# A change to a kernel

A Trainium2 kernel in raw Bass. Each change is traced through the code before it is run; then its result is given, and at the end why.

## The inputs

From the reference program:

~~~python
D_MODEL = 1024
BATCH = 1
SEQ = 256
DEPTH = 2
DEC_BATCH = 8
DEC_SEQ = 4
PAST_LEN = 2048
PAGE_SIZE = 128
GLA_HEADS = 4
GLA_DK = D_MODEL // 2
GLA_DV = D_MODEL
GLA_HDK = GLA_DK // GLA_HEADS
GLA_HDV = GLA_DV // GLA_HEADS
GLA_GATE_RANK = 16
GLA_TAU = 16.0
GLA_CHUNK = 64
GLA_SPLITS = [GLA_DK, 2 * GLA_DK, 2 * GLA_DK + GLA_DV, 2 * GLA_DK + 2 * GLA_DV]
GLA_IN = 2 * GLA_DK + 2 * GLA_DV + GLA_GATE_RANK
D_RNN = 1280
RG_BLOCKS = 8
RG_BLOCK = D_RNN // RG_BLOCKS
CONV_W = 4
RG_C = 8.0
PEER_HEADS = 8
PEER_NKEYS = 128
PEER_N = PEER_NKEYS * PEER_NKEYS
PEER_DQ = 256
PEER_DHALF = PEER_DQ // 2
PEER_TOPK = 16
PEER_TOKEN_BLOCK = 256
EPS = 1e-6
N_GLA = (DEPTH + 1) // 2
N_RG = DEPTH // 2
kernel_name = 'hybrid_gla_rglru_peer_step'
~~~

The reference program's inputs, by name, type and shape:

~~~text
x_prompt: float32 [1, 256, 1024]
x_sample: float32 [8, 4, 1024]
c_prompt: float32 [1, 1024]
c_sample: float32 [8, 1024]
state_gla: float32 [1, 8, 4, 128, 256]
state_rglru_h: float32 [1, 8, 1280]
state_rglru_conv: float32 [1, 8, 3, 1280]
ada_w: float32 [2, 1024, 6144]
ada_b: float32 [2, 6144]
norm_mix_g: float32 [2, 1024]
norm_ffn_g: float32 [2, 1024]
gla_w_in: float32 [1, 1024, 3088]
gla_w_gate2: float32 [1, 16, 512]
gla_b_gate: float32 [1, 512]
gla_onorm_g: float32 [1, 256]
gla_w_out: float32 [1, 1024, 1024]
rg_w_in: float32 [1, 1024, 2560]
rg_conv_w: float32 [1, 4, 1280]
rg_conv_b: float32 [1, 1280]
rg_w_a: float32 [1, 8, 160, 160]
rg_b_a: float32 [1, 1280]
rg_w_x: float32 [1, 8, 160, 160]
rg_b_x: float32 [1, 1280]
rg_lambda: float32 [1, 1280]
rg_w_out: float32 [1, 1280, 1024]
peer_w_q: float32 [2, 1024, 2048]
peer_sub_keys: float32 [2, 8, 2, 128, 128]
peer_u: float32 [2, 16384, 1024]
peer_v: float32 [2, 16384, 1024]
final_norm_g: float32 [1024]
~~~

## The kernel

This version passes the check below. Parts that the changes do not touch are left out, as marked.

~~~python
from contextlib import ExitStack
import concourse.bass as bass
from concourse import mybir
F32 = mybir.dt.float32
F32R = mybir.dt.float32r
U32 = mybir.dt.uint32
F16 = mybir.dt.float16
ALU = mybir.AluOpType
ACT = mybir.ActivationFunctionType
AX_X = mybir.AxisListType.X
P = 128
D = 1024
KD = D // P
SEQ = 256
NB, NT = 8, 4
T = SEQ + NB * NT
NSEQ = 1 + NB
EPS = 1e-6
HEADS, HDV = 4, 256
CH = 64
# ... lines 21 to 24 left out
RT = DR // P
PH, TOPK, NKEY = 8, 16, 128
SLOTS = PH * TOPK
TOKS = 4
LATE = SEQ // TOKS
# ... lines 30 to 92 left out
STREAM, SPLIT, LOWS, BANKED, RAW = {}, {}, {}, {}, {}
# ... lines 94 to 109 left out
def build_step(nc, xt, ct, par, con, ada, gla_in, w_lr, w_gate2, gla_out, wq, keys, u_tab, u_rows, v_tab, rg_in, gates,
               rg_out, rg_tail, gla_state, h_state, conv_state,
               y_out, gla_p_out, gla_s_out, h_out, conv_p_out, conv_s_out):
    with ExitStack() as ctx:
        def sb(name, shape, dt=F32):
            return ctx.enter_context(nc.sbuf_tensor(name, shape, dt))
        def sem(name):
            return ctx.enter_context(nc.semaphore(name))
        hid_split = sb("hid_split", [P, 2 * KD, T], F32R)
        hid_hi, hid_lo = hid_split[:, 0:KD, :], hid_split[:, KD:2 * KD, :]
# ... lines 120 to 134 left out
        arena = sb("arena", [P, NKEY * T])
# ... lines 136 to 185 left out
        xb = area(0, RT, T)
        yb = area(2880, RT, T)
        xc = area(5760, RT, T)
        g_r = area(8640, RT, T)
        g_i = area(11520, RT, T)
        av = area(14400, RT, T)
        mult = xb
# ... lines 193 to 195 left out
        tail = area(18160, 2, D)
# ... lines 197 to 199 left out
        HALF = RT // 2
# ... lines 201 to 225 left out
        def v_turned(kk):
            return pu[:, kk % 4, kk // 4 * SEQ:kk // 4 * SEQ + SEQ]
        v_tok_out = area(4096, 4, 512)
        def pcol(name, a=0, b=None):
            lo, hi = PAR_COLS[name]
            return parm[:, lo + a:hi if b is None else lo + b]
# ... lines 232 to 235 left out
        pu = ctx.enter_context(nc.psum_tensor("pu", [P, 4, 512], F32))
        pm = ctx.enter_context(nc.psum_tensor("pm", [P, 4, 512], F32))
# ... lines 238 to 262 left out
        split_used = sem("split_used")
# ... lines 264 to 271 left out
        smp_own = sem("smp_own")
        smp_ready = sem("smp_ready")
        smp_low = sem("smp_low")
        u_gelu = sem("u_gelu")
        u_prod = sem("u_prod")
        x_out = sem("x_out")
        x_back = sem("x_back")
# ... lines 279 to 284 stand in the diff
        v_evac_vec = sem("v_evac_vec")
        v_turn = sem("v_turn")
        s_mix = sem("s_mix")
        xs_ready = sem("xs_ready")
        picked_in = [sem(f"picked_in{b}") for b in range(GRING)]
        ids_ready = sem("ids_ready")
        hrep_ready = sem("hrep_ready")
# ... lines 292 to 313 left out
        (rg_side, conv_vec, conv_own, conv_ready, tanh_ready, exp_a_ready, sqrt_ready, sp_ready, gelu_y, lame_ready, hs_ready,
         gate_evac, gx_ready, h_ready, hg_pool, hg_ready) = [
            sem(n) for n in ("rg_side", "conv_vec", "conv_own", "conv_ready", "tanh_ready", "exp_a_ready", "sqrt_ready",
                             "sp_ready", "gelu_y", "lame_ready", "hs_ready", "gate_evac", "gx_ready", "h_ready", "hg_pool",
# ... lines 318 to 324 left out
        LOW_BEFORE = {"gla_in": 0, "gla_out": KD, "wq0": 2 * KD, "rg_in": 3 * KD, "rg_out": 4 * KD, "wq1": 5 * KD}
        HIGH_BEFORE = {"gla_in": 0, "gla_out": KD + 1, "wq0": 2 * KD + 2, "rg_in": 3 * KD + 3, "rg_out": 4 * KD + 4,
                       "wq1": 5 * KD + 4}
# ... lines 328 to 333 left out
        NORM_OF = {0: "gla_in", 1: "wq0", 2: "rg_in", 3: "wq1"}
        srcs = {"gla_out": gla_out,
                "wq0": wq[0], "wq1": wq[1], "rg_out": rg_out}
# ... lines 337 to 370 left out
        def _(sp_):
            def gap_load(g, first, last):
                for kk in range(first, last):
# ... lines 374 to 493 left out
        def _(pool):
# ... lines 495 to 500 left out
            def norm_samples(n, lay, j_shift):
# ... lines 502 to 517 left out
                pool.tensor_tensor(hid_lo[:, :, SEQ:T], hid[:, :, SEQ:T], hid_hi[:, :, SEQ:T].bitcast(F32),
                                   ALU.subtract).then_inc(smp_low, 1)
            def peer_pool(lay):
                m0, g0 = SPLIT[f"uv{lay}"], lay * LATE
# ... lines 522 to 529 left out
                def early_low(i, s, slot):
                    pool.wait_ge(hi_done, i * RING + (m0 + s + 1))
# ... lines 532 to 552 left out
                def late_low(i, c, slot):
                    pool.wait_ge(hi_done, i * 4 + (m0 + EARLY + c + 1))
# ... lines 555 to 564 left out
            for b in range(STATES_FIRST, NB):
                pool.wait_ge(split_used, SPLIT["gla_in"] + STATES_AFTER * (b - STATES_FIRST) + 2)
# ... lines 567 to 595 left out
            pool.dma_start(tail, rg_tail).then_inc(rg_side, 16)
            fold_squares(2)
            norm_samples(2, 1, 0)
            def tap_w(tap):
                return pcol("conv_w")[:, tap * RT:(tap + 1) * RT].unsqueeze(2).unsqueeze(3).to_broadcast([P, RT, NB, NT])
# ... lines 601 to 605 left out
            pool.tensor_copy(xs[:, :, :, 3:7], samples(xb)).then_inc(conv_own, 1)
# ... lines 607 to 617 left out
            pool.tensor_copy(cp_out, xb[:, :, SEQ - 3:SEQ]).then_inc(conv_own, 1)
            pool.wait_ge(conv_vec, 1)
            pool.tensor_tensor(samples(xc), samples(xc), tap_s, ALU.add).then_inc(conv_ready, 1)
# ... lines 621 to 624 left out
            for o in range(RT):
                pool.wait_ge(gate_evac, RT + o + 1)
                pool.tensor_tensor(g_i[:, o, :], g_i[:, o, :], xc[:, o, :], ALU.mult).then_inc(gx_ready, 1)
            pool.wait_ge(gelu_y, 1)
            pool.wait_ge(h_ready, 1)
            for o in range(HG_POOL):
                pool.tensor_tensor(yb[:, o, :], yb[:, o, :], g_r[:, o, :], ALU.mult).then_inc(hg_pool, 1)
            pool.wait_ge(hs_ready, 1)
            pool.dma_start(h_out, hl_out).then_inc(outs_done, 16)
            fold_squares(3)
            pool.wait_ge(split_used, SPLIT["wq1"])
            pool.dma_start(key, keys[1]).then_inc(key_in, 16)
            norm_samples(3, 1, 3)
            peer_pool(1)
            pool.wait_ge(w_ready, 2 * NKEY)
            pool.memset(ones, 1.0).then_inc(ones_set, 1)
            fold_squares(4)
            pool.wait_ge(outs_done, 16 * 3)
            pool.wait_ge(gla_p_done, 16)
            pool.wait_ge(st_out, 16 * NB)
        @block.scalar
        def _(act):
            own = [0]
            def link(ins):
                own[0] += 1
                ins.then_inc(act_own, 1)
                act.wait_ge(act_own, own[0])
# ... lines 652 to 666 left out
            def ada_bias(g, turned):
                act.wait_ge(ada_tr, 2 * g + 2)
                for kk in range(KD):
                    at = kk % 2 * P + kk // 2 * 32
                    o = ADA_ORDER[g]
                    last = act.activation(mod[:, o // 6, o % 6, kk, :], turned[:, at:at + NSEQ], ACT.Identity,
                                          bias=pcol("ada_b", o * KD + kk, o * KD + kk + 1))
# ... lines 674 to 684 left out
            def project(name, dest, after, gaps):
                total, m0, n0 = counts[name], SPLIT[name], STREAM[name]
                gap_half(gaps[0], 0)
                def group(i, first, halves=0):
                    for s in range(2 if first else 0, 4):
                        act.wait_ge(split_used, i * 4 + (m0 + s - 1))
                        if not (first and s < 2):
                            act.activation(dest[:, i * 4 + (s - 2), :], pu[:, (s - 2) % 4, 0:T], ACT.Copy).then_inc(pu_evac, 1)
# ... lines 693 to 700 left out
                for s in range(2):
                    act.wait_ge(split_used, m0 + total - 1 + s)
                    act.activation(dest[:, total - 2 + s, :], pu[:, 2 + s, 0:T], ACT.Copy).then_inc(pu_evac, 1)
                    slot, full = u_load(after, s)
                    high(slot, s, full)
            def next_high(n, c):
                m, n0 = SPLIT[NORM_OF[n]], STREAM[NORM_OF[n]]
                if m + c >= 2:
                    act.wait_ge(split_used, m + c - 1)
# ... lines 710 to 714 left out
            def root_table(out=mean[:, T - 1:T]):
                act.activation(out, pcol("final_g", 0, 1), ACT.Abs_reciprocal_sqrt)
            def norm_root(n):
# ... lines 718 to 720 left out
                act.activation(root, pm[:, 0, 0:T], ACT.Abs_reciprocal_sqrt, scale=1.0 / D,
                               bias=eps[:, 0:1]).then_inc(root_ready, 1)
# ... lines 723 to 726 left out
            def norm_high(n, lay, j_shift):
                for kk in range(KD):
                    if kk == (1 if n else 2):
                        act.wait_ge(smp_ready, n + 1)
                        act.activation(hid_hi[:, :, SEQ:T], hid[:, :, SEQ:T], ACT.Copy).then_inc(hh_ready, 1)
                    act.wait_ge(hid_ready, n * KD + kk + 1)
                    act.activation(hid_hi[:, kk, 0:SEQ], hid[:, kk, 0:SEQ], ACT.Identity,
                                   bias=mod[:, lay, j_shift, kk, 0:1]).then_inc(hh_ready, 1)
            def out_ahead(name):
                for c in range(2):
                    act.wait_ge(split_used, SPLIT[name] + c - 1)
                    high(c, c, (STREAM[name] // RING + 1) * 16)
            def project_out(name, n):
                m0, n0 = SPLIT[name], STREAM[name]
                for c in range(2, KD):
                    act.wait_ge(split_used, m0 + c - 1)
                    high(c % 4, c % 2, (n0 // RING + 1 + c // 4) * 16)
                    if name == "rg_out" and c == 2:
# ... lines 745 to 751 left out
            def peer(lay):
# ... lines 753 to 767 left out
                m0, g0 = SPLIT[name], lay * LATE
                full0 = (STREAM[name] // RING + 1) * 16
                def gelu(tile, s):
                    act.activation(acts[:, bass.ds(tile, 1), :], pu[:, s % 4, 0:SEQ].unsqueeze(1),
                                   ACT.Gelu_apprx_tanh).then_inc(pu_evac, 1)
                def gelu_in_place(s):
                    act.activation(pu[:, s % 4, 0:SEQ], pu[:, s % 4, 0:SEQ], ACT.Gelu_apprx_tanh).then_inc(u_gelu, 1)
# ... lines 775 to 778 left out
                def u_early(c):
                    if c >= 2:
                        act.wait_ge(split_used, m0 + c - 1)
# ... lines 782 to 786 left out
                def times_high(i, c):
# ... lines 788 to 790 left out
                    for t in range(TOKS):
                        last = act.activation(oh_w[:, 0, t, :], oh_eq[:, t, :], ACT.Copy,
                                              scale=sel_w[:, bass.ds(i * 16 + (c * TOKS + t), 1)])
                    last.then_inc(oh_hi_ready, 1)
                def late_start():
                    for c in range(2):
                        act.wait_ge(split_used, m0 + EARLY + c - 1)
# ... lines 798 to 803 left out
                def u_late(i, c):
                    times_high(i, c + 1)
                    act.wait_ge(split_used, i * 4 + (m0 + EARLY + c + 1))
                    gelu_in_place(c)
                    high((c + 2) % 4, c % 2, i * 16 + (full0 + EARLY * 4 + (c + 2) // 4 * 16))
                def weight_high(tile, s):
                    act.activation(hid_lo[:, s % 4, 0:SEQ].unsqueeze(1), acts[:, bass.ds(tile, 1), :], ACT.Copy).then_inc(wh_ready, 1)
                def v_step(c):
                    act.wait_ge(split_used, m0 + NKEY + c - 1)
# ... lines 813 to 827 left out
                def sample_step(c):
# ... lines 829 to 835 left out
                    for n in MIX_SCALE_AT.get(c, ()):
# ... lines 837 to 839 left out
                        act.activation(src if n else mix_acc, src, ACT.Identity,
                                       scale=pick_wa[:, n:n + 1]).then_inc(scaled_ready, 1)
# ... lines 842 to 857 left out
                for c in range(NKEY):
                    v_step(c)
                    sample_step(c)
                    if lay == 0 and c == 119:
                        act.activation(sp[:, 1, :], pcol("lam"), ACT.Abs).then_inc(lame_ready, 1)
                        act.wait_ge(lame_ready, 1)
                        act.activation(sp[:, 1, :], sp[:, 1, :], ACT.Exp, scale=-1.0).then_inc(lame_ready, 1)
# ... lines 865 to 874 left out
            ada_half(0, 0, pu[:, ADA_BANK[0], :])
            norm_root(0)
            ada_half(0, 1, pu[:, ADA_BANK[0], :])
            for half in range(2):
                ada_half(1, half, pu[:, ADA_BANK[1], :])
# ... lines 880 to 894 left out
            def gate_step(j):
# ... lines 896 to 898 left out
                if j == 6:
                    act.wait_ge(z_ready, 1)
                    for h in range(HEADS):
                        last = act.activation(e_pos[:, h, :], pm[:, h, 0:T], ACT.Abs, bias=pcol("b_gate", h, h + 1))
                    last.then_inc(absz_ready, 1)
                if j == 7:
                    act.wait_ge(absz_ready, 1)
                    link(act.activation(e_neg, e_pos, ACT.Exp, scale=-1.0))
                if j == 8:
                    act.activation(e_neg, e_neg, ACT.Ln, bias=1.0).then_inc(log_ready, 1)
                if j == 11:
                    act.wait_ge(cum_ready, 1)
                    act.activation(e_pos, decay, ACT.Exp, scale=1.0 / TAU).then_inc(exps_ready, 1)
                if j == 12:
                    act.wait_ge(dend_ready, 1)
                    act.activation(k_end, k_end, ACT.Exp, scale=1.0 / TAU).then_inc(edend_ready, 1)
                if j == 13:
                    act.activation(e_neg, decay, ACT.Exp, scale=-1.0 / TAU).then_inc(exps_ready, 1)
            def out_tile(t):
                act.wait_ge(split_used, SPLIT["gla_in"] + t + 1)
                act.activation(proj[:, t, :], pu[:, t % 2, 0:T], ACT.Copy if t < 16 else ACT.Silu).then_inc(pu_evac, 1)
            for j in range(24):
# ... lines 921 to 924 left out
                if j in MIX_ROW:
                    g, half = MIX_ROW[j]
                    ada_half(g, half, pu[:, ADA_BANK[g], :])
# ... lines 928 to 932 left out
                if j == 20:
                    o_copy(1)
                    act.wait_ge(os_ready, 1)
                    act.activation(o_sq[NCH], pu[:, 3, 0:HDV], ACT.Square)
                    act.activation(o_s, pu[:, 3, 0:HDV], ACT.Copy).then_inc(os_evac, 1)
                if j == 21:
                    o_copy(2)
                if j == 22:
# ... lines 941 to 945 left out
                    for n in range(2 * NCH + 1):
                        part = o_s if n == 2 * NCH else o_tok[n // 2][:, n % 2 * HDV:n % 2 * HDV + HDV]
                        act.activation(part, part, ACT.Identity, scale=o_root[:, n:n + 1]).then_inc(osc_ready, 1)
            m_out = SPLIT["gla_out"]
            out_tile(22)
            act.wait_ge(split_used, m_out - 1)
            high(0, 0, (STREAM["gla_out"] // RING + 1) * 16)
            out_tile(23)
            act.wait_ge(split_used, m_out)
            for kk in range(KD):
                if kk == 3:
                    act.wait_ge(og_ready, KD + 2)
                    act.activation(hid_hi[:, :, SEQ:T], gt[:, :, SEQ:T], ACT.Copy).then_inc(hh_ready, 1)
                act.wait_ge(og_ready, OG_AT[kk] + 1)
                act.activation(hid_hi[:, kk, 0:SEQ], gt[:, kk, 0:SEQ], ACT.Copy).then_inc(hh_ready, 1)
# ... lines 961 to 966 left out
                next_high(2, c)
            for kk in range(KD):
                square(2, kk)
            norm_root(2)
            act.wait_ge(mod_ready, 8)
            norm_high(2, 1, 0)
            gap_half(8, 0)
# ... lines 974 to 979 stand in the diff
                at, full = rg_load("w", c)
                high(at, c % 2, full)
            def sigmoids(gate, dst, bias):
                for o in range(RT):
                    act.wait_ge(gate_used, gate * RT + o + 1)
                    act.activation(dst[:, o, :], pm[:, (gate * RT + o) % 4, 0:T], ACT.Sigmoid,
                                   bias=pcol(bias, o, o + 1)).then_inc(gate_evac, 1)
            def tanhs(first, last):
                for o in range(first, last):
                    act.activation(mult[:, o, :], g_r[:, o, :], ACT.Tanh, scale=sp[:, 7, o:o + 1]).then_inc(tanh_ready, 1)
# ... lines 990 to 993 left out
            sigmoids(0, g_r, "b_a")
# ... lines 995 to 998 left out
            for o in range(RT):
                act.activation(av[:, o, :], g_r[:, o, :], ACT.Exp, scale=sp[:, 8, o:o + 1]).then_inc(exp_a_ready, 1)
            act.wait_ge(tanh_ready, RT)
            for half in range(2):
                tiles = slice(half * HALF, half * HALF + HALF)
# ... lines 1004 to 1009 left out
            act.activation(yb[:, 0:7, :], yb[:, 0:7, :], ACT.Gelu_apprx_tanh).then_inc(gelu_y, 1)
# ... lines 1011 to 1015 left out
            full_out = (STREAM["rg_out"] // RING + 1) * 16
            high(0, 0, full_out)
            rg_evac(19)
            act.wait_ge(split_used, SPLIT["rg_out"])
            for kk in range(KD):
# ... lines 1021 to 1026 left out
                act.activation(hid_hi[:, kk, :], yb[:, kk, :], ACT.Copy).then_inc(hh_ready, 1)
            gap_half(10, 0)
            project_out("rg_out", 3)
# ... lines 1030 to 1037 left out
        def _(pe):
            mm = pe.matmul
            def three(out, cols, kk, r_hi, r_lo, s, n_k, stop=True):
                s2 = s % 2
                mm(out, w_hi[:, s2, cols], r_hi, start=(kk == 0), stop=False)
                mm(out, w_hi[:, s2, cols], r_lo, start=False, stop=False)
                return mm(out, w_lo[:, s2, cols], r_hi, start=False, stop=(stop and kk == n_k - 1))
            def chunk(out, s2):
                for kk in range(KD):
                    last = three(out, slice(kk * P, kk * P + P), kk, hid_hi[:, kk, :], hid_lo[:, kk, :], s2, KD)
                return last
            def square_sum(n, kk):
# ... lines 1050 to 1057 left out
                last = mm(pm[:, 0, 0:T], ones, hid[:, kk, :], start=(kk == 0), stop=(kk == KD - 1))
                if kk == KD - 1:
                    last.then_inc(sum_ready, 1)
            def ada_chunk(a, slot, full, acc):
                kk = a % KD
                pe.wait_ge(raw_full[slot], full)
                for part in range(4):
                    last = mm(acc[32 * part:32 * part + NSEQ, 0:256], cond[:, kk, :], raw[:, slot, part * 256:part * 256 + 256],
                              start=(kk == 0), stop=(kk == KD - 1), skip_group_check=True)
                last.then_inc(raw_used, 1)
            def gap_sums(g):
                pe.wait_ge(gap_in[g], 16 * KD)
                for kk in range(KD):
                    for part in range(4):
                        last = mm(gap_acc(g)[32 * part:32 * part + NSEQ, :], cond[:, kk, :],
# ... lines 1073 to 1078 left out
            def first_sums(g):
                for kk in range(KD):
                    at, acc = g * KD + kk, pu[:, ADA_BANK[g], :]
                    if at % 2 == 0:
                        pe.wait_ge(first_in[at // 2], 16)
                    for part in range(4):
                        last = mm(acc[32 * part:32 * part + NSEQ, 0:256], cond[:, kk, :], first_w[:, at, part * 256:part * 256 + 256],
# ... lines 1086 to 1092 left out
            def turn(g, half):
                ada_turn(g, half, pu[:, ADA_BANK[g], 2 * P:4 * P])
# ... lines 1095 to 1098 left out
            def project(name, norm=None, gaps=()):
# ... lines 1100 to 1105 left out
                def group(i, first):
                    for s in range(4):
                        pe.wait_ge(lo_done, i * 4 + (l0 + s + 1))
                        if not first or u0 + s >= 4:
                            pe.wait_ge(pu_evac, i * 4 + (u0 + s - 3))
                        for kk in range(KD):
                            if first and s == 0 and norm is not None:
                                pe.wait_ge(hl_ready, LOW_BEFORE[name] + kk + 1)
                            last = three(pu[:, s, 0:T], slice(kk * P, kk * P + P), kk, hid_hi[:, kk, :], hid_lo[:, kk, :], s, KD)
                        last.then_inc(split_used, 1)
                        if first and s < 2 * len(gaps):
# ... lines 1117 to 1120 left out
            def peer(lay):
# ... lines 1122 to 1142 left out
                m0, n0, u0, l0, g0 = SPLIT[name], lay * NKEY, BANKED[name], LOWS[name], lay * LATE
# ... lines 1144 to 1156 left out
                def u_low(s, s2):
# ... lines 1158 to 1160 left out
                    last.then_inc(split_used, 1)
                def u_early(i, s, by_pool=True):
                    pe.wait_ge(hi_done, i * 4 + (m0 + s + 1))
# ... lines 1164 to 1170 left out
                def u_late(i, s, first, final=False):
                    pe.wait_ge(hi_done, i * 4 + (m0 + EARLY + s + 1))
# ... lines 1173 to 1220 left out
                def v_four(i, first=False, final=False):
                    for s in range(4):
# ... lines 1223 to 1238 left out
                        last.then_inc(split_used, 1)
# ... lines 1240 to 1325 left out
            def gla_piece(j):
# ... lines 1327 to 1349 left out
                if j == 15:
                    pe.wait_ge(qk_ready, 1)
                    pe.wait_ge(tr_evac, 4)
                    for c2 in range(NCH // 2):
                        for h in range(HEADS):
                            for half in range(2):
                                at = slice((2 * c2 + half) * CH, (2 * c2 + half + 1) * CH)
                                mm(pm[half * CH:half * CH + CH, 0, (c2 * 4 + h) * CH:(c2 * 4 + h + 1) * CH],
                                   k[:, h, at], q[:, h, at], start=True, stop=True)
                    for h in range(HEADS):
                        rows = slice(h // 2 * 32, h // 2 * 32 + 32)
                        last = mm(pm[rows, 1, h % 2 * 32:h % 2 * 32 + 32], k[:, h, SEQ:T], q[:, h, SEQ:T], start=True, stop=True)
# ... lines 1362 to 1388 left out
                if j == 21:
# ... lines 1390 to 1393 left out
                    sample_state(4, pu[:, 2:4, :])
# ... lines 1395 to 1409 left out
            for j in range(24):
                for a in MIX_ADA[j]:
                    if a == 32:
                        pe.wait_ge(mod_ready, 3)
                    ada_chunk(a, *mix_load("ada", a), pu[:, ADA_BANK[a // KD], :])
# ... lines 1415 to 1421 left out
                for kk in range(KD):
                    if j == 0:
                        pe.wait_ge(hl_ready, kk + 1)
                    last = three(pu[:, j % 2, 0:T], slice(kk * P, kk * P + P), kk, hid_hi[:, kk, :], hid_lo[:, kk, :], j, KD)
                last.then_inc(split_used, 1)
# ... lines 1427 to 1429 left out
            for c in range(KD):
# ... lines 1431 to 1433 left out
                for kk in range(KD):
                    if c == 0:
                        pe.wait_ge(hl_ready, LOW_BEFORE["gla_out"] + kk + 1)
                    last = three(pu[:, c % 4, 0:T], slice(kk * P, kk * P + P), kk, hid_hi[:, kk, :], hid_lo[:, kk, :], c, KD)
                last.then_inc(split_used, 1)
# ... lines 1439 to 1459 left out
            def rg_chunk(c):
                pe.wait_ge(lo_done, LOWS["rg_in"] + c + 1)
                pe.wait_ge(pu_evac, BANKED["rg_in"] + c - 3)
                for kk in range(KD):
                    if c == 0:
                        pe.wait_ge(hl_ready, LOW_BEFORE["rg_in"] + kk + 1)
                    last = three(pu[:, c % 4, 0:T], slice(kk * P, kk * P + P), kk, hid_hi[:, kk, :], hid_lo[:, kk, :], c, KD)
                last.then_inc(split_used, 1)
            def rg_gate(gate):
                pe.wait_ge(conv_ready, 1)
                for c in range(4 * gate, 4 * gate + 4):
# ... lines 1471 to 1474 left out
                    for n, (src, dst) in enumerate(pairs):
                        o = gate * RT + sg * HALF + dst
                        first = n == 0 or pairs[n - 1][1] != dst
                        done = n == len(pairs) - 1 or pairs[n + 1][1] != dst
                        if first and o >= 4:
                            pe.wait_ge(gate_evac, o - 3)
                        last = mm(pm[:, o % 4, 0:T], raw[:, slot, n * P:n * P + P], xc[:, sg * HALF + src, :],
                                  start=first, stop=done)
# ... lines 1483 to 1486 left out
                    rg_chunk(c)
                    if c < 4:
                        ada_turn(8 + c // 2, c % 2, gap_turned(8 + c // 2))
                else:
                    if c == 0:
                        pe.wait_ge(mod_ready, 10)
                    rg_gate(c)
# ... lines 1494 to 1499 stand in the diff
                    pe.wait_ge(pu_evac, BANKED["rg_out"] + o - 3)
                else:
                    pe.wait_ge(x_ready, 2 * KD + o - 3)
# ... lines 1503 to 1514 stand in the diff
                square_sum(3, kk)
            pe.wait_ge(mod_ready, 11)
            gap_sums(11)
            peer(1)
            pe.wait_ge(ones_set, 3)
            for kk in range(KD):
                square_sum(4, kk)
        @block.vector
        def _(dve):
            own = [0]
            tt_, ts, stt = dve.tensor_tensor, dve.tensor_scalar, dve.scalar_tensor_tensor
            def link(ins):
                own[0] += 1
                ins.then_inc(vec, 1)
                dve.wait_ge(vec, own[0])
# ... lines 1530 to 1538 left out
            def lows(name, first, gaps):
                for c in range(first, 8):
                    low(SPLIT[name] + c, c % 4, c % 2)
                    if c >= 4 and c % 2 == 0 and c // 2 - 2 < len(gaps):
                        gap_mods(gaps[c // 2 - 2])
                with dve.Fori(2, counts[name] // 4) as i:
                    for s in range(4):
                        low(i * 4 + (SPLIT[name] + s), s, s % 2)
            def next_low(n, c):
                low(SPLIT[NORM_OF[n]] + c, mix_load("w", c)[0] if n == 0 else c, c)
            def moving_low(src, name):
                dve.wait_ge(hh_ready, HIGH_BEFORE[name] + 1)
                tt_(hid_lo[:], src, hid_hi[:].bitcast(F32), ALU.subtract).then_inc(hl_ready, 1)
# ... lines 1552 to 1561 left out
            def norm_apply(n, lay, j_shift):
# ... lines 1563 to 1565 left out
                def low_part(kk):
                    dve.wait_ge(hh_ready, HIGH_BEFORE[name] + kk + (1 if kk < (1 if n else 2) else 2))
                    stt(hid_lo[:, kk, 0:SEQ], hid[:, kk, 0:SEQ], shift(kk), hid_hi[:, kk, 0:SEQ].bitcast(F32),
# ... lines 1569 to 1590 left out
                tt_(x[:, kk, SEQ:T], x_in[:, kk, SEQ:T], part, ALU.add).then_inc(x_ready, 1)
            def state_sample(b, banks):
                dve.wait_ge(os_ready, 1)
                dve.wait_ge(st_used, b + 1)
                for h in range(HEADS):
                    s_v, end = s_in[:, b, h * HDV:(h + 1) * HDV], SEQ + b * NT + NT - 1
                    stt(s_v, s_v, e_pos[:, h, end:end + 1], banks[:, h // 2, h % 2 * HDV:h % 2 * HDV + HDV], ALU.mult,
# ... lines 1598 to 1613 stand in the diff
                for part in range(2):
                    at = slice(part * 8, part * 8 + 8)
                    for a in range(n):
                        last = dve.max(out[:, a, at], values[:, a, 0:width])
                    link(last)
                    for a in range(n):
                        last = dve.max_index(out_i[:, a, at], out[:, a, at], values[:, a, 0:width])
# ... lines 1621 to 1624 left out
            def mods(first, last):
                for g in range(first, last):
                    dve.wait_ge(ada_tr, 2 * g + 2)
                    turned = pu[:, ADA_BANK[g], 2 * P:4 * P].rearrange("p (half part b) -> p part half b", half=2, part=4)
                    mods_of(g, turned)
            def mods_of(g, turned):
                by_half, j = "p (part half) b -> p part half b", ADA_ORDER[g]
                tt_(mod[:, j // 6, j % 6].rearrange(by_half, half=2), turned[:, :, :, 0:NSEQ],
                    bc(pcol("ada_b", j * KD, j * KD + KD), P, KD, NSEQ).rearrange(by_half, half=2),
# ... lines 1634 to 1637 left out
            def decay_terms(*odds):
                for odd in odds:
                    link(tt_(sp[:, 5, :], sp[:, 5, :], sp[:, 4, :], ALU.mult))
                    link(ts(sp[:, 5, :], sp[:, 5, :], 1.0 / odd, None, ALU.add))
            def decay_scale(part):
                if part == 0:
                    dve.wait_ge(lame_ready, 2)
                    link(ts(sp[:, 2, :], sp[:, 1, :], 2.0, None, ALU.add))
# ... lines 1646 to 1648 left out
                if part == 1:
                    link(ts(sp[:, 5, :], sp[:, 4, :], 1.0 / 17, 1.0 / 15, ALU.mult, ALU.add))
# ... lines 1651 to 1656 left out
                if part == 4:
                    link(ts(sp[:, 6, :], pcol("lam"), -4.0, 0.0, ALU.mult, ALU.max))
                    link(stt(sp[:, 7, :], sp[:, 5, :], 8.0, sp[:, 6, :], ALU.mult, ALU.add))
                    ts(sp[:, 8, :], sp[:, 7, :], -2.0, None, ALU.mult).then_inc(sp_ready, 1)
            def route(lay, tt):
# ... lines 1662 to 1682 left out
                flat = pos[:, 0:heads_n].rearrange("p h a -> p (h a)")
                ts(pa[:, 0:slots_n], flat, 4, None, ALU.logical_shift_right)
                link(ts(pb[:, 0:slots_n], flat, 15, None, ALU.bitwise_and))
# ... lines 1686 to 1708 left out
            def peer(lay):
                if lay:
                    dve.wait_ge(mod_ready, 11)
                norm_coef(1 + 2 * lay, pcol("ffn_g", lay * KD, lay * KD + KD), lay, 3)
# ... lines 1713 to 1720 left out
                m0, n0, u0, g0, l0 = SPLIT[name], lay * NKEY, BANKED[name], lay * LATE, lay * LATE
                link(ts(pa_f[:, 0:PICKS], slot_s[:, 0, :], float(NKEY), float(lay * NKEY * NKEY), ALU.mult, ALU.add))
# ... lines 1723 to 1749 left out
                def product(tile, s):
                    one = acts[:, bass.ds(tile, 1), :]
                    tt_(one, one, pu[:, s % 4, 0:SEQ].unsqueeze(1), ALU.mult).then_inc(u_prod, 1)
# ... lines 1753 to 1768 left out
                def weight_low(tile, n, s):
                    dve.wait_ge(wh_ready, n + 1)
                    tt_(hid_lo[:, 4 + s % 4, 0:SEQ].unsqueeze(1), acts[:, bass.ds(tile, 1), :],
                        hid_lo[:, s % 4, 0:SEQ].bitcast(F32).unsqueeze(1), ALU.subtract).then_inc(w_ready, 1)
# ... lines 1773 to 1814 left out
                dve.wait_ge(split_used, m0 + NKEY - 1)
                dve.wait_ge(hi_done, m0 + NKEY + 1)
# ... lines 1817 to 1835 left out
                for half in range(2):
                    if half == 0:
                        dve.wait_ge(v_bank, lay * 3 + 2)
                    else:
                        dve.wait_ge(split_used, m0 + 2 * NKEY)
# ... lines 1841 to 1852 left out
            norm_coef(0, pcol("mix_g", 0, KD), 0, 0)
            norm_apply(0, 0, 0)
            def state_chunk(c):
# ... lines 1856 to 1859 left out
                for h in range(HEADS):
                    add, end = pm[:, h // 2, (h % 2) * HDV:(h % 2 + 1) * HDV], c * CH + CH - 1
                    if c == 0:
                        dve.tensor_copy(s_pr[:, h, :], add).then_inc(s_new, 1)
                    else:
                        stt(s_pr[:, h, :], s_pr[:, h, :], e_pos[:, h, end:end + 1], add, ALU.mult, ALU.add).then_inc(s_new, 1)
# ... lines 1866 to 1871 left out
            def gla_step(j):
                if j == 2:
                    for kk in range(KD):
                        ts(hid[:, kk, 0:SEQ], hid[:, kk, 0:SEQ], mod[:, 0, 0, kk, 0:1], None, ALU.add).then_inc(hid_full, 1)
                if j == 3:
                    dve.memset(sc_s, 0.0)
                if j == 7:
                    dve.wait_ge(absz_ready, 1)
                    for h in range(HEADS):
                        last = ts(decay[:, h, :], pm[:, h, 0:T], pcol("b_gate", h, h + 1), 0.0, ALU.add, ALU.min)
# ... lines 1882 to 1911 left out
                if j == 17:
# ... lines 1913 to 1915 left out
                    for p in range(2):
                        rows = slice(p * 32, p * 32 + 32)
# ... lines 1918 to 1926 left out
                if j == 22:
                    out_sums(NCH)
                    link(out_sums(3))
                    ts(o_mean, o_sum, 1.0 / HDV, EPS, ALU.mult, ALU.add).then_inc(omean_ready, 1)
# ... lines 1931 to 1935 left out
            for j in range(2, 24):
                if j == 23:
                    state_sample(3, pm[:, 0:2, :])
                    state_sample(4, pu[:, 2:4, :])
                low(SPLIT["gla_in"] + j, mix_load("w", j)[0], j % 2)
# ... lines 1941 to 1943 left out
            def gated(kk):
# ... lines 1945 to 1949 left out
                stt(tile, turned, pcol("onorm_g", e, e + 1), tile, ALU.mult, ALU.mult).then_inc(og_ready, 1)
            m_out = SPLIT["gla_out"]
# ... lines 1952 to 1957 left out
            for e in range(2):
                turned = pm[:, 0, e * P:e * P + P].rearrange("p (h t) -> p h t", h=HEADS)
                tile = gt.rearrange("p (h e) t -> p h e t", e=2)[:, :, e, SEQ:T]
                stt(tile, turned, pcol("onorm_g", e, e + 1), tile, ALU.mult, ALU.mult).then_inc(og_ready, 1)
            hh0 = HIGH_BEFORE["gla_out"]
            for kk in range(KD):
                if kk == 1:
                    dve.wait_ge(hh_ready, hh0 + 4)
                    tt_(hid_lo[:, :, SEQ:T], gt[:, :, SEQ:T], hid_hi[:, :, SEQ:T].bitcast(F32), ALU.subtract).then_inc(og_low, 1)
                dve.wait_ge(hh_ready, hh0 + kk + (1 if kk < 3 else 2))
                tt_(hid_lo[:, kk, 0:SEQ], gt[:, kk, 0:SEQ], hid_hi[:, kk, 0:SEQ].bitcast(F32), ALU.subtract).then_inc(hl_ready, 1)
            low(m_out + 1, 1, 1)
            state_sample(5, pm[:, 2:4, :])
            out_rows("gla_out", 1, 0, 2)
            peer(0)
            for c in range(2):
                next_low(2, c)
            norm_coef(2, pcol("mix_g", KD, 2 * KD), 1, 0)
            norm_inverse(2)
            norm_apply(2, 1, 0)
# ... lines 1978 to 1985 stand in the diff
                             xc[:, o, back:SEQ], ALU.mult, ALU.add))
            def rg_low(c):
                low(m0 + c, rg_load("w", c)[0], c % 2)
            for c in range(2, 15):
                rg_low(c)
                if c == 4:
                    gap_mods(8)
# ... lines 1993 to 1998 left out
            def halves(half):
                tiles = slice(half * HALF, half * HALF + HALF)
                a, m = av[:, tiles, :], mult[:, tiles, :]
                return a, m, samples(a)[:, :, :, 0], samples(m)[:, :, :, 0], g_i[:, tiles, :], g_r[:, tiles, :], h0[:, tiles, :]
            def prepare(half):
                a, m, a0, _, _, _, h_in = halves(half)
                dve.wait_ge(exp_a_ready, HALF * half + HALF)
                dve.wait_ge(sqrt_ready, half + 1)
                link(stt(m, a, 1.0, m, ALU.add, ALU.mult))
                dve.memset(a[:, :, 0:1], 0.0)
# ... lines 2009 to 2022 stand in the diff
                dve.wait_ge(split_used, m0 + c - 1)
                dve.tensor_copy(w_hi[:, c % 2, :], raw[:, at, :]).then_inc(hi_done, 1)
# ... lines 2025 to 2035 stand in the diff
                    dve.wait_ge(pu_evac, BANKED["rg_in"] + RT + o + 1)
                tt_(yb[:, o, :], yb[:, o, :], g_r[:, o, :], ALU.mult).then_inc(hg_ready, 1)
# ... lines 2038 to 2051 stand in the diff
            dve.tensor_copy(hl_out[:, :, 1:NSEQ], samples(g_r)[:, :, :, NT - 1]).then_inc(hs_ready, 1)
            out_rows("rg_out", 3, 1, 2)
            peer(1)
            norm_inverse(4)
            for kk in range(KD):
                stt(hid[:, kk, :], x[:, kk, :], pcol("final_g", kk, kk + 1), root, ALU.mult, ALU.mult).then_inc(out_ready, 1)
_PARAMS = ["xt", "ct", "par", "con", "ada", "gla_in", "w_lr", "w_gate2", "gla_out", "wq", "keys", "u_tab", "u_rows", "v_tab",
           "rg_in", "gates", "rg_out", "rg_tail", "gla_state", "h_state", "conv_state"]
_OUTS = [("y", (P, KD, T)), ("gla_p", (P, HEADS, HDV)), ("gla_s", (NB, P, D)), ("h", (P, RT, NSEQ)),
         ("conv_p", (P, RT, 3)), ("conv_s", (P, RT, NB, 3))]
def kernel(**inputs):
# ... lines 2063 to 2065 left out
    w = {n: np.asarray(a) for n, a in inputs.items()}
    def chunks(a):
        kk, n = a.shape[0] // P, a.shape[1] // P
# ... lines 2069 to 2073 left out
    parts = {"ada_b": w["ada_b"], "mix_g": w["norm_mix_g"], "ffn_g": w["norm_ffn_g"], "final_g": w["final_norm_g"],
             "b_gate": w["gla_b_gate"], "onorm_g": w["gla_onorm_g"], "lam": w["rg_lambda"], "b_a": w["rg_b_a"],
             "b_x": w["rg_b_x"], "conv_w": w["rg_conv_w"], "conv_b": w["rg_conv_b"]}
# ... lines 2077 to 2096 left out
    arrays = {
# ... lines 2098 to 2113 left out
        "rg_out": chunks(w["rg_w_out"][0][:D]),
# ... lines 2115 to 2137 left out
~~~

## The check

Each version is built for the chip and then run in the instruction-level simulator with its race detector on. The run must end, and the outputs must be finite and agree with the reference within bounds. A version can fail by a data race, a semaphore race, a deadlock, NaN or inf, wrong values, a read of memory that it has not written, or a refusal by the build. The simulator fills memory that was never written with NaN and refuses most reads of bytes that still belong to an earlier tile.

## Change 1, to the kernel above

~~~diff
--- before.py
+++ after.py
@@ -279,6 +279,8 @@
         preset = sem("preset")
         o_turned = [pm[:, 2, :], pm[:, 3, :], pu[:, 2, :], pu[:, 3, :]]
         v_bank = sem("v_bank")
+        conv_first = sem("conv_first")
+        tail_done = sem("tail_done")
         u_read = sem("u_read")
         v_first = sem("v_first")
         v_evac_act = sem("v_evac_act")
@@ -974,6 +976,9 @@
             rows, m_rg = area(0, 2 * RT, T), SPLIT["rg_in"]
             def rg_evac(c):
                 act.wait_ge(split_used, m_rg + c + 1)
+                if c < RT:
+                    act.activation(xc[:, c, :], pu[:, c % 4, 0:T], ACT.Identity, scale=pcol("conv_w", 3 * RT + c, 3 * RT + c + 1),
+                                   bias=pcol("conv_b", c, c + 1)).then_inc(conv_first, 1)
                 act.activation(rows[:, c, :], pu[:, c % 4, 0:T], ACT.Copy if c < 17 else ACT.Gelu_apprx_tanh).then_inc(pu_evac, 1)
             def rg_step(c):
                 rg_evac(c - 2)
@@ -1494,6 +1499,10 @@
             pe.wait_ge(gate_evac, 2 * RT)
             gap_sums(10)
             pe.wait_ge(rg_side, 48)
+            def rg_tail_sums(o):
+                for e in range(2):
+                    last = mm(pu[:, o % 4, 0:T], tail[:, e, o * P:o * P + P], yb[:, KD + e, :], start=False, stop=(e == 1))
+                last.then_inc(tail_done, 1)
             for o in range(KD):
                 pe.wait_ge(lo_done, LOWS["rg_out"] + o + 1)
                 if o < 4:
@@ -1503,12 +1512,14 @@
                 for kk in range(KD):
                     if o == 0:
                         pe.wait_ge(hl_ready, LOW_BEFORE["rg_out"] + kk + 1)
-                    three(pu[:, o % 4, 0:T], slice(kk * P, kk * P + P), kk, hid_hi[:, kk, :], hid_lo[:, kk, :], o, KD, stop=False)
-                if o == 0:
+                    last = three(pu[:, o % 4, 0:T], slice(kk * P, kk * P + P), kk, hid_hi[:, kk, :], hid_lo[:, kk, :], o, KD,
+                                 stop=False)
+                last.then_inc(split_used, 1)
+                if o == 1:
                     pe.wait_ge(hg_ready, RT - HG_POOL)
-                for e in range(2):
-                    last = mm(pu[:, o % 4, 0:T], tail[:, e, o * P:o * P + P], yb[:, KD + e, :], start=False, stop=(e == 1))
-                last.then_inc(split_used, 1)
+                    rg_tail_sums(0)
+                if o:
+                    rg_tail_sums(o)
                 if o < 2:
                     ada_turn(10, o, gap_turned(10))
             for kk in (0, KD - 2, KD - 1):
@@ -1598,16 +1609,21 @@
                         ALU.add).then_inc(stn_ready, 1)
             def out_rows(name, n, lay, j_gate):
                 m0 = SPLIT[name]
+                def sums_done(count):
+                    if name == "rg_out":
+                        dve.wait_ge(tail_done, count)
+                    else:
+                        dve.wait_ge(split_used, m0 + count)
                 for c in range(2, KD):
                     low(m0 + c, c % 4, c % 2)
                     if name == "rg_out" and c == 4:
                         gap_mods(10)
                     if name == "gla_out" and c < 4:
                         state_sample(c + 4, pm[:, 0:2, :] if c == 2 else pm[:, 2:4, :])
-                    dve.wait_ge(split_used, m0 + c - 1)
+                    sums_done(c - 1)
                     residual(c - 2, pu[:, (c - 2) % 4, 0:T], x, lay, j_gate)
                 for c in (KD - 2, KD - 1):
-                    dve.wait_ge(split_used, m0 + c + 1)
+                    sums_done(c + 1)
                     residual(c, pu[:, c % 4, 0:T], x, lay, j_gate)
                     next_low(n, c - KD + 2)
             def top16(values, n, width, out, out_i):
@@ -1978,8 +1994,7 @@
             m0, cw = SPLIT["rg_in"], pcol("conv_w")
             def conv_tile(o):
                 dve.wait_ge(pu_evac, BANKED["rg_in"] + o + 1)
-                link(ts(xc[:, o, :], xb[:, o, :], cw[:, 3 * RT + o:3 * RT + o + 1], pcol("conv_b", o, o + 1),
-                        ALU.mult, ALU.add))
+                dve.wait_ge(conv_first, o + 1)
                 for tap in range(3):
                     back = 3 - tap
                     link(stt(xc[:, o, back:SEQ], xb[:, o, 0:SEQ - back], cw[:, tap * RT + o:tap * RT + o + 1],
@@ -2009,14 +2024,15 @@
                 link(dve.memset(m[:, :, 0:1], 1.0))
                 link(tt_(h_in, a0, h_in, ALU.mult))
                 link(dve.memset(a0, 0.0))
-            def recur(half):
+            def inputs(half):
                 a, m, _, b0, xi, h, h_in = halves(half)
                 dve.wait_ge(gx_ready, HALF * half + HALF)
                 link(tt_(m, m, xi, ALU.mult))
                 link(tt_(b0, b0, h_in, ALU.add))
+            def scan(first, end):
                 flat = "p a t -> p (a t)"
-                dve.tensor_tensor_scan(h.rearrange(flat), a.rearrange(flat), m.rearrange(flat), 0.0, ALU.mult,
-                                       ALU.add).then_inc(h_ready, 1)
+                dve.tensor_tensor_scan(g_r[:, first:end, :].rearrange(flat), av[:, first:end, :].rearrange(flat),
+                                       mult[:, first:end, :].rearrange(flat), 0.0, ALU.mult, ALU.add).then_inc(h_ready, 1)
             for c in range(15, 19):
                 at, full = rg_load("w", c)
                 dve.wait_ge(raw_full[at], full)
@@ -2025,11 +2041,11 @@
                 rg_low(c)
             for half in range(2):
                 prepare(half)
-            recur(0)
+            inputs(0)
+            scan(0, HALF)
             rg_low(19)
-            recur(1)
+            inputs(1)
             low(SPLIT["rg_out"], 0, 0)
-            dve.wait_ge(h_ready, 2)
             dve.wait_ge(gelu_y, 1)
             def times_h(o):
                 if o >= 7:
@@ -2038,14 +2054,18 @@
             def turned_low(kk):
                 dve.wait_ge(hh_ready, HIGH_BEFORE["rg_out"] + kk + 1)
                 tt_(hid_lo[:, kk, :], yb[:, kk, :], hid_hi[:, kk, :].bitcast(F32), ALU.subtract).then_inc(hl_ready, 1)
-            for kk in range(3):
+            for kk in range(2):
                 turned_low(kk)
-                times_h(5 + kk)
-            for kk in range(3, 6):
+            scan(HALF, KD)
+            dve.wait_ge(h_ready, 2)
+            for o in range(5, KD):
+                times_h(o)
+                turned_low(o - 3)
+            for kk in range(5, KD):
                 turned_low(kk)
             low(SPLIT["rg_out"] + 1, 1, 1)
-            for kk in range(6, KD):
-                turned_low(kk)
+            scan(KD, RT)
+            dve.wait_ge(h_ready, 3)
             for o in (8, 9):
                 times_h(o)
             dve.tensor_copy(hl_out[:, :, 0:1], g_r[:, :, SEQ - 1:SEQ])
~~~

### Trace

1. Hunks in diff order.
 - Semaphores `conv_first` and `tail_done` are added.
 - ACT `rg_evac(c)`, c < RT = 10, adds an ACTIVATE from `pu[:, c % 4]` into `xc[:, c, :]`.
 - PE: the tail products of `rg_out` move to `rg_tail_sums(o)`. `split_used` is now raised by the last product of `three`, and tile 0's tail comes after tile 1's main products.
 - DVE `out_rows` waits on `tail_done` for `rg_out`.
 - `conv_tile` drops its `ts` and waits on `conv_first`.
 - `recur` splits into `inputs` and `scan(first, end)`.
 - The recurrence now runs as scans over tiles 0-4, 5-7 and 8-9.
 - The `times_h` and `turned_low` order changes, and a wait `h_ready >= 3` is added.

2. Operands of the new ACTIVATE. `Identity` computes scale*in+bias. The scale is `pcol("conv_w", 3 * RT + c, 3 * RT + c + 1)`, [P,1], the same columns as the removed `cw[:, 3 * RT + o:...]`; the bias is the same `conv_b` column. ScalarE may read PSUM, and it evaluates the affine as one fp32 multiply-add. The source is the PSUM value that is then copied to `xb`, so the numbers match up to rounding. The operands are legal.

3. Does PE refill bank c % 4 too early? ACT reads the bank twice, and `pu_evac` rises on the second read. The Trainium skill's PSUM page calls the ScalarE queue strict FIFO. PE chunk c waits `BANKED["rg_in"] + c - 3`, so chunk 4 waits for evacuation 0, whose later instruction carries the increment. The unchanged `o_sq[NCH]` and `o_s` pair has the same form, with only `os_evac` on the second. Both reads precede the refill.

4. Who owned the `xc` bytes before ACT writes them? `xc` starts at 5760 and each tile is 288 wide: tile 0 is 5760-6048, tile 1 is 6048-6336. `v_tok_out` is 4096-6144 and overlaps both. ACT writes tile 0 only after `act.wait_ge(split_used, m_rg + c + 1)`, c = 0. That is PE's first `rg_in` chunk, which waits on `hl_ready` from `norm_apply(2, 1, 0)`, which follows `peer(0)` on DVE. Turned-output reads by PE precede that chunk in its order. The peer's `acts` uses also lie upstream. The scratch placed by omitted `area` lines cannot be checked; no printed line puts a live reader there.

5. Who orders ACT's `xc` write with its readers? DVE waits `conv_first >= o + 1`: 1 for o = 0, 6 for o = 5, 10 for o = 9. ACT alone increments it, ten times, in tile order. The three `stt` then update `[back:SEQ]` in place. The sample columns written by ACT are added to by Pool after `conv_vec >= 1`. The line raising `conv_vec` is left out; it follows conv work that has waited for tile 9. PE gates and Pool's `g_i * xc` come after `conv_ready`. The xb readers still have `pu_evac`. No access is left loose.

6. Does splitting the scan break a carry? The old scan of a half began with initial 0.0, and `prepare` sets `a[:, :, 0:1]` to 0 at each tile's first column, so state resets at every tile. Starting at tile 8 with 0.0 is equal to continuing. The ranges 0-5, 5-8 and 8-10 cover each tile once. `inputs(1)` links its two updates of all of tiles 5-9 before either later scan reads.

7. Counts on `h_ready`: 1, 2, 3. Pool waits 1 and uses tiles below HG_POOL. `hg_ready` is raised by DVE for o = 5, 6, 7, 8, 9, five times, and PE waits `RT - HG_POOL`; the tiles starting at 5 imply HG_POOL = 5, so that is 5. Pool reads `g_r[0:5]` from the first scan only. DVE waits 2 before `times_h(5)` and 3 before `times_h(8)`. The copy into `hl_out` over all tiles is also after 3. The removed early wait protected products and the copy into `hl_out`, which now have their own.

8. Can the ACT and DVE order lock? DVE does `turned_low(0)`, `turned_low(1)`, the scan, then o=5 with low 2, o=6 with low 3, o=7 with low 4, then lows 5, 6, 7. Low 2 needs ACT's copy of a Pool tile. Low 5 needs ACT's copy of yb[5], available since `times_h(5)`. Low 7 needs yb[7], whose product is already issued; o = 7 waits `pu_evac` RT+8, served by `rg_evac(17)`. Each low is served. `low(SPLIT["rg_out"] + 1, 1, 1)` now follows lows 6 and 7; those need only ACT copies fed by products already issued. The ACT lines for the second high part and the `hg_ready` waits are left out, and nothing printed makes them need chunk 1.

9. PE, o = 0: main products into bank 0 with `stop=False`, `split_used` m0+1, then `ada_turn(10, 0)`. o = 1: main products into bank 1, wait `hg_ready`, tail 0 into bank 0, tail 1 into bank 1. Does anything clear bank 0's bits between? A `first_mm` clears only its own 2 KiB bank per quadrant, and chunk 1 starts in bank 1. `gap_turned(10)` has an omitted definition. It is read by DVE at c == 4, after `low(m0 + 4)` which needs progress through chunks 0, 1 and 2, that fill banks 0, 1 and 2. The printed order thus favours `pm`. The partial sum stays marked, and the tail adds.

10. Completion of sums: `tail_done` goes 1, 2 at o = 1, then 3..8. `out_rows`: c=2 waits 1 and takes tile 0; c=4 waits 3 for tile 2; c=7 waits 6 for tile 5; the last two wait 7 and 8. Each matches tile+1. PE o=4 waits `x_ready` 2*KD+1, residual 0, which needs tail_done 1: raised at o=1. o=7 needs residual 3, tail_done 4, raised at o=3. Lows for c = 4 come after residual 1, tail_done 2. No cycle.

11. Does early `split_used` free something the tail still reads? Its printed `rg_out` consumers are the w_hi/w_lo halves and ring slots, which the tail does not use. `tail` and `yb[8:10]` are arena bytes reused only in `peer(1)`, after residual 7 and its tail_done 8. `hid_hi` is rewritten after the next norm. `gla_out` keeps `split_used`, m0 + c - 1, as before.

12. Cycle over `gap_half(10, ...)`: ACT's half 0 comes before `project_out` and needs `gap_sums(10)`, already issued. High 2 needs m0+1, now available without the tail, a weaker demand. `ada_turn(10, 1)` follows chunk 1 as before.

13. Weighing: no fault follows from the printed lines. The riskiest new access is tile 0's late tail sum into a bank left open. It is closed by `rg_tail_sums(0)` using `start=False`, with chunk 1 in another bank and `sums_done` waiting on `tail_done`. The early `xc` write is closed by the `split_used` wait. Omitted scratch placement leaves slight doubt. The forecast is that the version passes.

Verdict before the run: it passes the check (chance of passing: 86 in 100).

### Result

The version failed with a data race.

~~~text
RaceCondition: Single-core race (core 0)
WRITE(arena) without proper synchronization with prior op READ(arena) which is PE instruction #7683, but this WRITE is only synchronized with PE instructions through #7682. The current op is SDMA packets on SWDGE queue 0 (qPoolDynamic) engines 0,1,2,3,4,5,6,7,8,9,10,11,12,13,14,15 (#85 on engine 0).
Prior Instruction I-9803 :  PE Matmult out=[dt.float32@pu_set+1536:[[2048, 128], [1, 288]]] in=[dt.float32@arena_set+5184:[[36864, 128], [1, 288]], dt.float32@arena_set+19056:[[36864, 128], [1, 128]]] start_tensor_calc=False stop_tensor_calc=False tile_size=(128, 128) tile_position=(0, 0) 
Current Instruction I-1636 :  PL DMACopy wait:S[split_used]>=332 out=[dt.float32@arena_set+4608:[[36864, 128], [1, 2048]]] in=[dt.float32@in_keys_set+262144:[[2048, 128], [1, 2048]]] queue=qPoolDynamic mode=Copy oob_is_err=True cce_op=AluOpType.bypass single_packet=False ant_dge_precooked=False  update:S[key_in]+=16
~~~

## Trying a fix

The late WRITE is Pool's `pool.dma_start(key, keys[1])`, filling arena columns 4608-6656. The prior READ is PE #7683. Its moving input at 5184 is `yb[:, 8, :]` (2880 + 8*288), and 19056 = 18160 + 7*128 is `tail[:, 0, ...]` for o = 7. Pool's wait is `split_used` >= 332, that is `SPLIT["wq1"]`, the count after all eight `rg_out` chunks. The change moved that increment from the tail's last product to the last product of `three`, so it covers only #7682. Step 11 wrongly put the reuse after residual 7. A repair must make Pool wait for all eight tails, the e = 1 read of `yb[:, 9, :]` included. `tail_done` >= KD does so; moving `split_used` back would undo the split. No other printed wait needs the same mending.

~~~diff
--- before.py
+++ after.py
@@ -635,5 +635,5 @@
             pool.dma_start(h_out, hl_out).then_inc(outs_done, 16)
             fold_squares(3)
-            pool.wait_ge(split_used, SPLIT["wq1"])
+            pool.wait_ge(tail_done, KD)
             pool.dma_start(key, keys[1]).then_inc(key_in, 16)
             norm_samples(3, 1, 3)
~~~

`tail_done` is raised once per tile, twice at o = 1, and reaches 8 on the e = 1 product of o = 7, after every main product in PE order. The key load therefore follows both reads of `yb`. PE needs no new key to get there, so no printed cycle arises. The risk left is a left-out line that also took `split_used` as the end of the tail, or a later fault that this one hid. Chance of passing: 85 in 100.

The patched version passed the check.

The run confirms that with `pool.wait_ge(tail_done, KD)` the reported race is gone and no other failure shows; on a chip the patched version was not run. By the message, the early count covers every PE instruction through #7682, not that one alone. The patch cures the fault. It holds the `key` load behind the last tail, as before the change, and gives up no part of the change. That no left-out line took the early count as the end of the tail was shown only by this passing check.

## Why change 1 failed

The rule: by itself a wait protects only the reads and writes that are ordered before the increments it counts. It comes from the message and the code. Before the change the guard was the increment's place on each tile's final product. The Trainium skill's TensorE page says matmuls complete in program order, so the last tail count covers every earlier read. On a chip only a semaphore holds this DMA behind PE's reads, so new keys could enter the sum; the SWDGE first-byte latency may hide the fault but does not order the two.

The trace in hindsight. Step 11 went wrong. It asked the right question, then closed it with "Its printed `rg_out` consumers are the w_hi/w_lo halves and ring slots" and "reused only in `peer(1)`, after residual 7". Pool has a printed consumer just before `peer_pool(1)`, the wait in front of the `key` load, and no step visited it. Step 13 rested on this: it named tile 0's late tail sum as "The riskiest new access", while the access that failed was tile 7's tail read of `yb[:, 8, :]`.

The placement of `key` is not printed in the code, and only the message gives it, but a DMA held until every `rg_out` increment may well guard bytes that `rg_out` reads, and the tail products had just left that guard. The printed order showed that the count can be met before `rg_tail_sums(7)` has run, and no printed Pool line in the failing version waits for `tail_done`.

Step 9's "The printed order thus favours `pm`" was a guess about the bank of `gap_turned(10)`, not a closure. The arithmetic of steps 4, 7 and 10 holds on recount.

To carry over. When a semaphore increment moves to an earlier instruction, list every wait on that semaphore on all engines, DMA issuers included, and check for each whether it also guarded reads or writes of the instructions now left after the increment, and whether another wait still guards them.
